# A change to a kernel

A Trainium2 kernel in raw Bass. Each change is traced through the code before it is run; then its result is given, and at the end why.

## The inputs

From the reference program:

~~~python
D_MODEL = 1024
BATCH = 1
SEQ = 1024
DEPTH = 1
CHUNK = 64
Q_BLOCK = 128
SGU_CHUNK = 128
HEAD_DIM = 64
D_ATTN = D_MODEL // 2
N_ATTN_HEADS = D_ATTN // HEAD_DIM
D_SGU = D_MODEL // 2
SGU_GROUP_DIM = 64
N_SGU_GROUPS = D_SGU // SGU_GROUP_DIM
D_MIX = D_ATTN + D_SGU
D_IN = 3 * D_ATTN + N_ATTN_HEADS + 2 * D_SGU
D_FF = -(-8 * D_MODEL // (3 * 256)) * 256
EPS = 1e-6
CTX_LEN = 256
GRID_W = 64
N_HEADS = 16
N_KV_HEADS = 4
GROUP = N_HEADS // N_KV_HEADS
HEAD_DIM_2 = D_MODEL // N_HEADS
ATTN_WIDTH = N_HEADS * HEAD_DIM_2
KV_WIDTH = N_KV_HEADS * HEAD_DIM_2
WINDOW = 128
ROPE_BASE = 10000.0
CONV_WIDTH = D_MODEL
CONV_SIZE = 3
N_EXPERTS = 16
EXPERT_FF = D_MODEL
CAPACITY_FACTOR = 2
N_MOD = 6
IN_WIDTH = ATTN_WIDTH + 2 * KV_WIDTH + 3 * CONV_WIDTH + 2 * D_MODEL
NEG_INF = -1e30
_drawn_inputs = setup_inputs
def setup_inputs(seed=0):
    out = dict(first_inputs(seed))
    for name, value in second_inputs(seed + 1).items():
        if name != "x":
            out[name + "_2"] = value
    return out
def setup_inputs(seed=0):
    import zlib
    import numpy as np
    out = dict(_drawn_inputs(seed))
    spreads = {}
    factors = {'sgu_ln_g': 4.874,
     'sgu_ln_b': 8.0,
     'ctx_2': 20.699,
     'b_mod_2': 3.038,
     'norm1_g_2': 7.39,
     'attn_sink_2': 8.0,
     'norm2_g_2': 51.621,
     'final_norm_g_2': 7.518,
     'c_ctx_2': 5.181,
     'w_proj_attn_2': 3.121}
    for name, (base, spread) in spreads.items():
        noise = np.random.default_rng([zlib.crc32(name.encode()), seed]).standard_normal(out[name].shape)
        drawn = base * np.exp(spread * noise) if base else spread * noise
        out[name] = jnp.asarray(drawn.astype(out[name].dtype))
    for name, factor in factors.items():
        out[name] = (out[name] * factor).astype(out[name].dtype)
    return out
~~~

## The kernel

This version passes the check below. Parts that the changes do not touch are left out, as marked.

~~~python
from contextlib import ExitStack
import numpy as np
import concourse.bass as bass
from concourse import mybir
F32 = mybir.dt.float32
F32R = mybir.dt.float32r
U32 = mybir.dt.uint32
ALU = mybir.AluOpType
ACT = mybir.ActivationFunctionType
AX = mybir.AxisListType
KB = 256
EPS = 1e-6
NEG = -1.0e30
NT = 8
SLAB = 204
AR0 = 48
SHARED = {
    "pe_once": "f_acc vec_turned kc_acc ws_turned sg_acc top_turned top_reversed",
    "act_once": "act_in kc_out_a ws_out_a sink_exp",
    "dve_once": "setup_bs setup_vec gate gate_c kc_out_v ws_masked ws_out_v zb_clear rows_sum rows_gain "
                "softmax lg_shifted top top_idf top_taken chosen idx_out "
                "cx_scaled cx_shifted xt2_scaled x2_last",
    "pool_once": "xt2 gu_sum h_out",
    "rows_dma": "rows_in xrows_in", "grow_dma": "sqrow_a crows_in", "sqrow_dma": "sqrow_b grow_in", "x1_dma": "x1_back cx_in",
    "scaled_a": "at_scaled_a zu_scaled_a",
    "scaled_v": "x_scaled at_scaled_v zu_scaled_v xt1_scaled xt1_diff_v",
    "scaled_p": "at_scaled_p xt1_diff_p",
    "high": "x_high at_high zu_high xn2_high h_high md_high o2_high y_high m2_high xe_high hb_high",
    "low": "x_low at_low zu_low xn2_low h_low o2_low y_low m2_low hb_low xe_low md_low",
    "s_acc": "s1_acc s2_acc", "s_max": "s1_max s2_max", "s_exp": "s1_exp s2_exp",
    "p_turned": "p1_turned p2_turned", "p_out_a": "p1_out_a p2_out_a", "p_out_v": "p1_out_v p2_out_v",
    "o_acc": "o1_acc o2_acc", "o_out": "o1_out o2_out",
    "out_a": "q1_out_a v1_out_a v2_out_a z_out b_out u_out g_out dn_s1 dn_neg",
    "out_v": "q1_out_v v1_out_v v2_out_v f_out",
    "pe_route": "lg_acc lg_turned hx2_turned aff_turned", "act_route": "lg_out lg_exp act_table hx2_out_a",
    "dve_route": "hx2 hx2_out_v x3_gated x3_half~",
    "load1": "x_in1 e_raw2 h_in1", "load2": "x_in2 e_raw3 h_in2", "load3": "x_in3 e_raw4 h_in3", "load4": "x_in4 e_raw5 h_in4",
    "load5": "x_in5 e_raw6 h_in5", "load6": "x_in6 e_raw7 h_in6", "load7": "x_in7 e_raw8 h_in7",
    "load8": "cb_in0 e_raw9 wd_in0", "load9": "cb_in1 e_raw10 wd_in1",
# ... lines 40 to 46 stand in the diff
class Marks:
    def __init__(self, new_sem):
        self.new_sem, self.sems, self.count, self.value = new_sem, {}, {}, {}
    def sem(self, name):
        name = SEM_OF.get(name, name)
        if name not in self.sems:
            self.sems[name] = self.new_sem("s_" + name.strip("~"))
        return self.sems[name]
    def counted(self, name):
        return self.count.get(SEM_OF.get(name, name), 0)
    def again(self):
        self.count = {}
class Unsent:
    def then_inc(self, sem, by):
        return self
class Engine:
    def __init__(self, name, e, marks):
        self.name, self.e, self.marks, self.seen = name, e, marks, {}
        self.turn, self.freed, self.kept = 0, [None] * 8, ()
    def did(self, name, *key):
        return self._counted(name, key, 1)
    def landed(self, name, *key):
        return self._counted(name, key, 16)
    def named(self, name, *key):
        self.marks.value[(name, *key)] = self.marks.counted(name)
    def _counted(self, name, key, by):
        m = self.marks
        m.count[SEM_OF.get(name, name)] = m.counted(name) + by
        m.value[(name, *key)] = m.value[(name,)] = m.counted(name)
        return m.sem(name), by
    def wait_ge(self, name, *key):
        m = self.marks
        if self.e is None:
            return
        value = m.value[(name, *key)] if key or name[-1] != "~" else m.counted(name)
        sem = m.sem(name)
        if self.seen.get(sem.name, 0) < value:
            self.e.wait_ge(sem, value)
            self.seen[sem.name] = value
# ... lines 86 to 97 left out
        return Unsent() if self.e is None else self.e.matmul(o, l, r, start=first, stop=last, **k)
# ... lines 99 to 107 left out
        return Unsent() if self.e is None else self.e.scalar_tensor_tensor(out=o, in0=a, scalar=s, in1=b, op0=op0, op1=op1)
# ... lines 109 to 128 left out
    def max(self, o, i):
        return Unsent() if self.e is None else self.e.max(o, i)
# ... lines 131 to 134 left out
    def dma_start(self, o, i):
        return Unsent() if self.e is None else self.e.dma_start(o, i)
    def dma_add(self, o, i):
        return Unsent() if self.e is None else self.e.dma_start(o, i, accum_op=ALU.add)
    def indirect_dma_start(self, *a, **k):
        return Unsent() if self.e is None else self.e.indirect_dma_start(*a, **k)
def shaped(v, dims):
    if len(dims) == 2:
        return v.rearrange("p (a b) -> p a b", b=dims[1])
    if len(dims) == 3:
        return v.rearrange("p (a b c) -> p a b c", b=dims[1], c=dims[2])
    return v
# ... lines 147 to 160 left out
):
    ctx = ExitStack()
    with ctx:
# ... lines 164 to 172 left out
        rows_dram = nc.dram_tensor("rows_scratch", [2, 6144], F32, kind="Internal").ap()
# ... lines 174 to 177 left out
        def piece(kb, n, dt):
            at_ = (int(kb * KB), n, dt)
            if at_ not in pieces:
                assert at_[0] + n <= SLAB * KB, (kb, n)
                pieces[at_] = nc.alloc_sbuf_tensor_at(f"m{len(pieces)}", [128, n], dt, offset=base + 4 * at_[0])
            return pieces[at_][:]
# ... lines 184 to 189 left out
        def sm(*dims):
# ... lines 191 to 194 left out
            return shaped(v, dims)
        def ar(kb, *dims):
            return shaped(piece(AR0 + kb, int(np.prod(dims)), F32), dims)
        def rr(kb, *dims):
            return shaped(piece(AR0 + kb, int(np.prod(dims)), F32R), dims)
# ... lines 200 to 204 left out
        WT = []
# ... lines 206 to 232 left out
        W_GU = len(WT)
        for c in range(22):
            pair(w_gate_up[0], c * 128, 2816 + c * 128)
        W_K2 = len(WT)
# ... lines 237 to 267 left out
        def w_raw(n):
            _, nk, cols_, _ = WT[n]
            return piece(8 * (n % 2), 2048, F32)[:, 0:nk * cols_].rearrange("p (k n) -> p k n", n=cols_)
        def w_split(n):
            _, nk, cols_, _ = WT[n]
            kb = 16 + 16 * (n % 2) if n < W_O2 + 2 else AR0 + 88 + 16 * (n - W_O2 - 2)
            s, lo = piece(kb, 4096, F32R), 2048 if nk * cols_ > 1024 else 1024
            return tuple(s[:, o:o + nk * cols_].rearrange("p (k n) -> p k n", n=cols_) for o in (0, lo))
        def w_load(sp, n):
            parts, nk, cols_, _ = WT[n]
            if n >= 2:
                sp.wait_ge("w_low", n - 2)
            for place, src in parts:
                sp.dma_start(place(w_raw(n)), src).then_inc(*sp.landed(f"w_raw{n % 2}", n))
        def w_high(act, n):
            if n >= W_END:
                return
            _, nk, cols_, gain = WT[n]
# ... lines 286 to 298 left out
        def w_low(dve, n):
            if n >= W_END:
                return
            _, nk, cols_, gain = WT[n]
# ... lines 303 to 305 left out
                dve.tensor_tensor(L, v, H.bitcast(F32), ALU.subtract).then_inc(*dve.did("w_low", n))
# ... lines 307 to 340 left out
        def turn4(pe, src, k0, m, sem, key, freed_by):
            b = pe.bank(*freed_by)
            bank_of[(sem, *key)] = b
            for k in range(m):
                t = pe.transpose(PS[:, b, tile128(k)], src[:, tile128(k0 + k)], ident)
# ... lines 346 to 350 left out
        def square(act, src, acc, sem, *key, junk=None):
            act.wait_ge("act_junk~")
            act.activation(sil[0] if junk is None else junk, src, ACT.Square, accum_out=acc).then_inc(*act.did("act_junk~", sem, *key))
# ... lines 354 to 384 left out
        def setup_sp(sp):
            for i in range(NT):
                sp.dma_start(X[:, i, :], x[0, tile128(i), :]).then_inc(*sp.landed(f"x_in{i}", "x"))
            w_load(sp, 0)
            w_load(sp, 1)
# ... lines 390 to 492 left out
        def in_sp(sp):
            for n in range(W_V, W_V + 2):
                w_load(sp, n)
            cb_load(sp, 0)
            cb_load(sp, 1)
            for n in range(W_QK[1], W_Z + 1):
                w_load(sp, n)
            cb_load(sp, 2)
            w_load(sp, W_Z + 1)
            cb_load(sp, 3)
            w_load(sp, W_Z + 2)
            w_load(sp, W_Z + 3)
# ... lines 505 to 508 left out
            w_load(sp, W_O)
# ... lines 510 to 564 left out
        S1 = [[ar(80 + 8 * j + 4 * a, 1024) for a in range(2)] for j in range(2)]
# ... lines 566 to 596 left out
        def turn1(pe, s, c):
# ... lines 598 to 603 left out
            for j in range(m):
                a, k = divmod(f + j, i + 1)
                pe.wait_ge("s1_exp", s, a)
                t = pe.transpose(PS[:, b, tile128(j)], S1[s % 2][a][:, tile128(k)], ident)
# ... lines 608 to 680 left out
        def exp1(act, s, a):
# ... lines 682 to 684 left out
            v = S1[s % 2][a][:, 0:n]
# ... lines 686 to 708 left out
        def max1(dve, s):
# ... lines 710 to 712 left out
            for a in range(2):
# ... lines 714 to 718 left out
                dve.tensor_tensor_reduce(out=S1[s % 2][a][:, 0:n], in0=scores(b[0])[:, 0:n] if len(b) > 1 else PS[:, b[0], 0:n],
# ... lines 720 to 908 left out
        def merge_sp(sp):
            for n in range(W_O + 1, W_GU + 1):
                w_load(sp, n)
# ... lines 912 to 934 left out
        def merge_act(act):
# ... lines 936 to 947 left out
            for c in range(2):
                w_high(act, W_O + c + 2)
                if c:
                    for P in "P1 P2 P6 P7".split():
# ... lines 952 to 961 left out
        def merge_dve(dve):
# ... lines 963 to 981 left out
            for c in range(2):
                w_low(dve, W_O + c + 2)
                if c:
                    for P in "P1 P2 P6 P7".split():
# ... lines 986 to 1089 left out
        GU_ORDER = "P1 P6 P2 P7 P5 P4 P3".split()
        GU_B = {"P1": "B11", "P2": "B21", "P3": "B22", "P4": "T4", "P5": "T1", "P6": "T2", "P7": "T3"}
        XN = {T: (rr(kb, 4, 512), rr(kb + 8, 4, 512)) for T, kb in (
            ("B11", 32), ("B21", 48), ("B22", 0), ("T1", 16), ("T2", 64), ("T3", 80), ("T4", 128))}
        ffn_row = ar(128, 1024)
        t2 = [ar(132 + 2 * i, 512) for i in range(4)]
        S_of = {S: ar(144 + 2 * n, 4, 128) for n, S in enumerate(("S1", "S2", "S3", "S4"))}
        ho = [ar(112, 1024), ar(116, 1024)]
        u2, u3 = ar(124, 512), ar(126, 512)
        def xn_source(T, i):
            a, b = half512(0), half512(1)
            return {"B11": x1[:, i, a], "B21": x1[:, i, b], "B22": x1[:, i + 4, b], "T1": x1[:, i, a],
                    "T3": x1[:, i + 4, a], "T2": t2[i], "T4": x1[:, i, b]}[T]
        def xn_ready(T, i):
            if T[0] == "B":
                return "xt1_scaled", i + 4 * (T == "B22")
            return ("xt1_diff_v", i) if T == "T1" else ("xt1_diff_p", T, i)
# ... lines 1107 to 1116 left out
        def xn_diff_pool(pool, T, i):
            a, b = half512(0), half512(1)
            pool.wait_ge("xt1_diff_v", i)
            if T == "T3":
# ... lines 1121 to 1141 left out
        def gu_source(c, P):
            v = w_raw(W_GU + c)
            return {"P1": v[:, 0:4, 0:128], "P2": v[:, 4:8, 0:128], "P4": v[:, 4:8, 128:256], "P6": S_of["S2"],
                    "P7": S_of["S3"], "P5": S_of["S1"], "P3": S_of["S4"]}[P]
        def gu_split(c, P):
            n = (7 * c + GU_ORDER.index(P)) % 8
            kb = 16 + 16 * ((W_O + n // 4) % 2) + 4 * (n % 4)
            return tuple(piece(kb + a, 512, F32R).rearrange("p (k n) -> p k n", n=128) for a in (0, 2))
        def gu_high(act, c, P):
            if c == 22:
                return
            m = 7 * c + GU_ORDER.index(P)
            act.wait_ge(f"w_raw{(W_GU + c) % 2}", W_GU + c)
            if P in ("P6", "P7", "P5", "P3"):
                act.wait_ge("gu_sum", c, {"P6": "S2", "P7": "S3", "P5": "S1", "P3": "S4"}[P])
# ... lines 1157 to 1160 left out
            act.activation(gu_split(c, P)[0], gu_source(c, P), ACT.Copy).then_inc(*act.did("w_high", W_GU + c, P))
        def gu_low(dve, c, P):
# ... lines 1163 to 1165 left out
            dve.wait_ge("w_high", W_GU + c, P)
            dve.tensor_tensor(L, gu_source(c, P), H.bitcast(F32), ALU.subtract).then_inc(*dve.did("w_low", W_GU + c, P))
            if P == "P3":
                dve.named("w_low", W_GU + c)
        def gu_sums(pool, c):
            if c == 22:
                return
            v = w_raw(W_GU + c)
            a11, a12, a21, a22 = (v[:, k:k + 4, n:n + 128] for n in (0, 128) for k in (0, 4))
            pool.wait_ge(f"w_raw{(W_GU + c) % 2}", W_GU + c)
            for S, P, a, b, op in (("S1", "P5", a21, a22, ALU.add), ("S2", "P6", S_of["S1"], a11, ALU.subtract),
                                   ("S3", "P7", a11, a21, ALU.subtract), ("S4", "P3", a12, S_of["S2"], ALU.subtract)):
                if c:
                    pool.wait_ge("w_low", W_GU + c - 1, P)
                if S == "S2":
                    pool.wait_ge("gu_sum", c, "S1")
                if S == "S4":
                    pool.wait_ge("gu_sum", c, "S2")
                pool.tensor_tensor(S_of[S], a, b, op).then_inc(*pool.did("gu_sum", c, S))
        def gu_product(pe, c, P):
            H, L = gu_split(c, P)
            Bh, Bl = XN[GU_B[P]]
            if P == "P2":
                bank_of["gu_acc", c, P] = bank_of["gu_acc", c, "P1"]
# ... lines 1190 to 1193 left out
            else:
                bank_of["gu_acc", c, P] = pe.bank(*{"P1": ("gu_silu", c, 0), "P6": ("gu_up", c, "U2"), "P7": ("gu_up", c, "U3"),
                                                    "P5": ("gu_up", c, "C12"), "P4": ("gu_up", c, "C21")}[P])
            pe.wait_ge("w_low", W_GU + c, P)
# ... lines 1198 to 1202 left out
            if c == 21 and P in ("P5", "P3"):
                w_done[W_GU + 20 + (P == "P3")] = ("gu_acc", c, P)
        def gu_s1(c):
            return ar(120, 512) if c else sil[1]
        def gu_first(act, c):
            act.wait_ge("gu_acc", c, "P1")
            if c:
                act.wait_ge("gu_up", c - 1, "U2")
            act.activation(gu_s1(c), ps("gu_acc", c, "P1"), ACT.Copy).then_inc(*act.did("gu_silu", c, "s1"))
# ... lines 1212 to 1233 left out
        def gu_c21(dve, c):
            dve.wait_ge("gu_acc", c, "P4")
            dve.tensor_tensor(ho[c % 2][:, 0:512], u3, ps("gu_acc", c, "P4"), ALU.subtract).then_inc(*dve.did("gu_up", c, "C21"))
# ... lines 1237 to 1257 left out
        cx = shaped(piece(16, 2048, F32), (2, 1024))
        cA1row, csh1row, A1row, sh1row = piece(24, 1024, F32), piece(28, 1024, F32), ar(68, 1024), ar(72, 1024)
# ... lines 1260 to 1264 left out
        DN_ORDER = "P1 P2 P5 P6 P7 P4 P3".split()
        hs = [tuple(rr(32 + 4 * j + a, 512) for a in (0, 2)) for j in range(4)]
        ws = [tuple(rr(48 + 4 * j + a, 512) for a in (0, 2)) for j in range(4)]
        h_all, w_all = ar(96, 8, 512), [ar(144, 4, 512), shaped(piece(0, 2048, F32), (4, 512))]
# ... lines 1269 to 1271 left out
            return w_all[j // 4][:, j % 4:j % 4 + m, :]
        h_slot = [h_all[:, j, :] for j in range(8)]
        w_slot = [w_all[j // 4][:, j % 4, :] for j in range(8)]
        t_all, s_all = ar(64, 11, 512), ar(112, 11, 512)
        dU2, dU3 = ar(134, 4, 512), ar(86, 4, 512)
        H_RING = [(P, t, b) for P, b in (("P1", "A11"), ("P2", "A12"), ("P7", "A11"), ("P4", "A22")) for t in range(11)]
        W_RING = [(P, t, b) for P, b in (("P1", "B11"), ("P2", "B21"), ("P7", "B22")) for t in range(11)]
        CHUNKS = [(0, 4), (4, 4), (8, 3)]
        def ring_slot(j):
            return (j if j < 22 else j + 2) % 8
        def ring_before(j):
            users = [i for i in range(j) if ring_slot(i) == ring_slot(j)]
            return users[-1] if users else None
        H_AT = {(P, t): j for j, (P, t, b) in enumerate(H_RING)}
        W_AT = {(P, t): j for j, (P, t, b) in enumerate(W_RING)}
        def dn_step(P, t):
            return 11 * DN_ORDER.index(P) + t
        def h_block(b, t0, nt):
            r0 = 128 * (t0 + 11 * (b[2] == "2"))
            return h_dram[r0:r0 + 128 * nt, half512(int(b[1]) - 1)]
        def w_block(b, t0, nt):
            r0 = 128 * (t0 + 11 * (b[1] == "2"))
            return w_down[0][r0:r0 + 128 * nt, half512(int(b[2]) - 1)]
        def blocks(v):
            return v.rearrange("(t p) n -> p t n", p=128)
        def h_ring_load(sp, j):
            (P, t, b), s_ = H_RING[j], ring_slot(j)
            c = t + 11 * (b[2] == "2")
            sp.wait_ge(f"h_st{c % 2}", c)
            if ring_before(j) is not None:
                sp.wait_ge("h_low", dn_step(*H_RING[ring_before(j)][0:2]), "A")
            sp.dma_start(h_slot[s_], h_block(b, t, 1)).then_inc(*sp.landed(f"h_in{s_}", "d", j))
        def w_ring_load(sp, j):
            (P, t, b), s_ = W_RING[j], ring_slot(j)
            if ring_before(j) is not None:
                P_, t_, _ = W_RING[ring_before(j)]
                sp.wait_ge("h_low", dn_step(P_, t_), "B")
                if P_ == "P1":
                    sp.wait_ge("x2_half", "T1", t_ // 4)
# ... lines 1311 to 1322 stand in the diff
            else:
                sp.wait_ge("h_low", dn_step("P7", 10), "B")
            sp.dma_start(w_slot[t % 4], w_block("B22", t, 1)).then_inc(*sp.landed(f"wd_in{t % 4}", "last", t))
        def ffn_sp(sp):
            w_load(sp, W_GU + 1)
            w_load(sp, W_GU + 2)
# ... lines 1329 to 1335 stand in the diff
            sp.wait_ge("rows_st")
            sp.wait_ge("w_low", W_GU + 21)
            for t in range(8):
                h_ring_load(sp, t)
                w_ring_load(sp, t)
        def down_sp(sp):
            sp.wait_ge("gu_acc", 21, "P7")
            sp.dma_start(t_all, blocks(w_block("B12", 0, 11))).then_inc(*sp.landed("ct_in"))
            for j in range(8, 10):
                h_ring_load(sp, j)
                w_ring_load(sp, j)
            sp.wait_ge("gu_acc", 21, "P4")
# ... lines 1348 to 1378 stand in the diff
            sp.wait_ge("h_low", 76, "B")
            sp.dma_start(sinT, sin_t).then_inc(*sp.landed("cs_in"))
            sp.wait_ge("md_turned", "x", 4, 4)
            sp.wait_ge("h2_sum", 1, 3)
            sp.dma_start(cosT, cos_t).then_inc(*sp.landed("cs_in"))
        def ffn_pe(pe):
            for i in range(4):
                turn_xn(pe, "B11", i)
                turn_xn(pe, "B21", i)
            for i in range(4):
                turn_xn(pe, "B22", i)
            gu_product(pe, 0, "P1")
            for i in range(4):
                turn_xn(pe, "T1", i)
            gu_product(pe, 0, "P2")
            for i in range(4):
                turn_xn(pe, "T3", i)
            for i in range(4):
                turn_xn(pe, "T2", i)
            gu_product(pe, 0, "P7")
            gu_product(pe, 0, "P5")
            for i in range(4):
                turn_xn(pe, "T4", i)
            for P in "P6 P4 P3".split():
                gu_product(pe, 0, P)
            for c in range(1, 22):
                for P in GU_ORDER:
                    gu_product(pe, c, P)
                for m in mod_done(c - 1):
                    mod_sum_pe(pe, m)
        DN_TAKEN = {"P1": "dn_s1", "P2": "C11", "P5": "C22", "P6": "U2", "P7": "U3", "P4": "C21", "P3": "C12"}
        def dn_bank(P, i):
            return i + 4 * (P in ("P5", "P3"))
        def down_pe(pe):
            for P in DN_ORDER:
                added = P in ("P2", "P3")
                for t in range(11):
                    n = dn_step(P, t)
                    (ah, al), (bh, bl) = hs[n % 4], ws[n % 4]
                    pe.wait_ge("h_low", n, "B")
                    for i in range(4):
                        b = dn_bank(P, i)
                        if t == 0:
                            pe.take(b, *(("dn_s1", i) if P == "P1" else ("x2_half", DN_TAKEN[P], i)))
                        mm3(pe, PS[:, b, :], (ah[:, tile128(i)], al[:, tile128(i)]), (bh, bl), t == 0 and not added, t == 10,
                            **(dict(skip_group_check=True) if added else {})).then_inc(*pe.did("dn_acc", n, i))
                    if P == "P3" and 2 <= t < 6:
                        _, a, k0 = md_parts[t - 2]
# ... lines 1427 to 1430 left out
        def ffn_act(act):
# ... lines 1432 to 1435 left out
            for P in "P5 P4 P3".split():
# ... lines 1437 to 1440 left out
            for i in range(4):
                xn_high(act, "T1", i)
            gu_silu0(act, 0)
            for T in "T3 T2 T4".split():
# ... lines 1445 to 1449 left out
            for c in range(22):
                if c:
                    gu_first(act, c)
                gu_high(act, c + 1, "P1")
# ... lines 1454 to 1456 left out
                for P in "P2 P7 P5 P4 P3".split():
# ... lines 1458 to 1464 left out
        def added(S, t):
            c = t // 4
            if S in ("T2", "T4", "S4"):
                return f"dn_add_{S[0]}{'0bc'[c]}", S, c
            return "x2_half", S, c
        def dn_source(n, x):
            P, t = DN_ORDER[n // 11], n % 11
            if x == "A":
                if P in ("P5", "P6", "P3"):
                    return s_all[:, t, :], added({"P5": "S1", "P6": "S2", "P3": "S4"}[P], t)
                j = H_AT[P, t]
                return h_slot[ring_slot(j)], added("S3", t) if P == "P7" else (f"h_in{ring_slot(j)}", "d", j)
            if P in ("P5", "P6", "P4"):
                return t_all[:, t, :], added({"P5": "T1", "P6": "T2", "P4": "T4"}[P], t)
            if P == "P3":
                return w_slot[t % 4], (f"wd_in{t % 4}", "last", t)
            j = W_AT[P, t]
            return w_slot[ring_slot(j)], added("T3", t) if P == "P7" else (f"wd_in{ring_slot(j)}", "d", j)
        def dn_highs(act, n):
            for x, ring in (("A", hs), ("B", ws)):
                v, ready = dn_source(n, x)
                act.wait_ge(*ready)
                if n >= 4:
                    act.wait_ge("dn_acc", n - 4, 3)
                else:
                    act.wait_ge("gu_acc", 21, "P1" if x == "A" else "P2")
                if x == "B" and n >= 66:
                    act.activation(ring[n % 4][0], v, ACT.Copy, scale=-1.0).then_inc(*act.did("h_high", n, x))
                else:
                    act.activation(ring[n % 4][0], v, ACT.Copy).then_inc(*act.did("h_high", n, x))
        def dn_lows(dve, n):
            for x, ring in (("A", hs), ("B", ws)):
                H, L = ring[n % 4]
                dve.wait_ge("h_high", n, x)
                if x == "B" and n >= 66:
                    dve.scalar_tensor_tensor(L, dn_source(n, x)[0], -1.0, H.bitcast(F32), ALU.mult, ALU.subtract).then_inc(
                        *dve.did("h_low", n, x))
                else:
                    dve.tensor_tensor(L, dn_source(n, x)[0], H.bitcast(F32), ALU.subtract).then_inc(*dve.did("h_low", n, x))
        def ring_rows(at_, P, ring, sem, c):
            t0, m = CHUNKS[c]
            js = [at_[P, t0 + a] for a in range(m)]
# ... lines 1507 to 1513 stand in the diff
                ready.append(("ct_in",))
            elif S == "S1":
                out_, a, b, op, ready = sv, sv, aside, ALU.add, []
            elif S == "S2":
                out_, a, b, op, ready = sv, aside, sv, ALU.subtract, [("h_low", dn_step("P5", t0 + m - 1), "A")]
            else:
                v, ready = ring_rows(H_AT, "P7", h_ring, "h_in", c) if S == "S3" else ring_rows(W_AT, "P7", w_ring, "wd_in", c)
                out_, a, b, op = v, v, aside, ALU.subtract
# ... lines 1522 to 1528 stand in the diff
            v = t_all[:, t0:t0 + m, :]
            act.wait_ge("h_low", dn_step("P6", t0 + m - 1), "B")
            act.activation(v, v, ACT.Copy, scale=-1.0).then_inc(*act.did("dn_neg", "T4", c))
        SQ_ORDER = [(0, i) for i in range(4)] + [(1, i) for i in range(4, 8)] + [(0, i) for i in range(4, 8)] + [(1, i) for i in range(4)]
        SQ_READY = {(0, 0): "C11", (1, 4): "C22", (0, 4): "C21", (1, 0): "C12"}
        def sq_buf(c, i):
            return x2_sq[SQ_ORDER.index((c, i)) % 2]
        def dn_squares(act, c, tiles):
            for i in tiles:
                q = SQ_ORDER.index((c, i))
                act.wait_ge("x2_half", SQ_READY[c, i // 4 * 4], i % 4)
                if q >= 2:
                    act.wait_ge("h2_sum", *SQ_ORDER[q - 2])
                square(act, x2[:, i, half512(c)], ssq[:, i, c:c + 1], "x2", i, c, junk=sq_buf(c, i))
        def down_act(act):
            for n in range(4, 77):
# ... lines 1545 to 1551 stand in the diff
                        act.wait_ge("dn_acc", 10, i)
                        act.activation(dU2[:, i, :], PS[:, i, :], ACT.Copy).then_inc(*act.did("dn_s1", i))
                if n in (26, 28):
                    dn_squares(act, 0, (n - 26, n - 25))
                if n == 36:
                    act.wait_ge("cx_in")
                    for a in range(2):
                        for z in range(2):
                            square(act, cx[:, a, half512(z)], ssqc[:, a, z:z + 1], "cx", a, z, junk=ar(94, 512))
                if n == 38:
                    root_of(act, ssumc, "cx")
                if n in (63, 65):
                    dn_squares(act, 1, (n - 59, n - 58))
                if n == 70:
                    dn_squares(act, 0, range(4, 8))
                if n == 71:
                    h2_root(act, 1)
                if n >= 73:
                    md_high(act, *md_parts[n - 73], hch)
        def ffn_dve(dve):
            inverse_of(dve, ssum[:, 0:4], rs8[:, 0:4], "x1", 0)
            xt1_scale(dve, 0)
            xt1_scale(dve, 1)
            x1_mean(dve, 1)
            xt1_scale(dve, 2)
            xt1_scale(dve, 3)
            inverse_of(dve, ssum[:, 4:8], rs8[:, 4:8], "x1", 1)
            for i in range(4):
                xn_low(dve, "B11", i)
                xn_low(dve, "B21", i)
                xt1_scale(dve, 4 + i)
                xn_diff_dve(dve, i)
            for P in "P5 P4 P3".split():
                gu_low(dve, 0, P)
            for T in "B22 T1 T3 T2 T4".split():
                for i in range(4):
                    xn_low(dve, T, i)
            for c in range(22):
                qs = mod_at(c)
                gu_u2(dve, c)
                for P in "P1 P6 P2".split():
# ... lines 1593 to 1599 left out
                gu_low(dve, c + 1, "P4")
# ... lines 1601 to 1636 left out
        def dn_result(dve, what):
            for i in range(4):
                if what == "C11":
                    dve.wait_ge("dn_acc", dn_step("P2", 10), i)
                    dve.wait_ge("x1_back", "first")
                    xs = x2[:, i, half512(0)]
                    dve.tensor_tensor(xs, PS[:, i, :], xs, ALU.add).then_inc(*dve.did("x2_half", "C11", i))
                elif what == "U2":
                    dve.wait_ge("dn_acc", dn_step("P6", 10), i)
                    dve.wait_ge("dn_s1", i)
                    dve.tensor_tensor(dU2[:, i, :], dU2[:, i, :], PS[:, i, :], ALU.subtract).then_inc(*dve.did("x2_half", "U2", i))
                elif what == "U2_in":
                    dve.wait_ge("x2_half", "U2", i)
                    dve.wait_ge("x1_back", "second")
                    xs = x2[:, i, half512(1)]
                    dve.tensor_tensor(xs, xs, dU2[:, i, :], ALU.add).then_inc(*dve.did("x2_half", "U2_in", i))
                elif what == "U3":
                    dve.wait_ge("dn_acc", dn_step("P7", 10), i)
                    dve.wait_ge("x2_half", "U2", i)
                    dve.tensor_tensor(dU3[:, i, :], PS[:, i, :], dU2[:, i, :], ALU.add).then_inc(*dve.did("x2_half", "U3", i))
                elif what == "U3_in":
                    dve.wait_ge("x2_half", "U3", i)
                    dve.wait_ge("x1_back", "last")
                    xs = x2[:, i + 4, half512(1)]
                    dve.tensor_tensor(xs, xs, dU3[:, i, :], ALU.add).then_inc(*dve.did("x2_half", "U3_in", i))
                elif what == "U3_in0":
                    dve.wait_ge("x2_half", "U3", i)
                    dve.wait_ge("x1_back", "last")
                    xs = x2[:, i + 4, half512(0)]
                    dve.tensor_tensor(xs, xs, dU3[:, i, :], ALU.add).then_inc(*dve.did("x2_half", "U3_in0", i))
                elif what == "C22":
                    dve.wait_ge("x2_half", "U3_in", i)
                    xs = x2[:, i + 4, half512(1)]
                    dve.wait_ge("dn_acc", dn_step("P5", 10), i)
                    dve.tensor_tensor(xs, xs, PS[:, i + 4, :], ALU.subtract).then_inc(*dve.did("x2_half", "C22", i))
                elif what == "C21":
                    dve.wait_ge("x2_half", "U3_in0", i)
                    xs = x2[:, i + 4, half512(0)]
                    dve.wait_ge("dn_acc", dn_step("P4", 10), i)
                    dve.tensor_tensor(xs, PS[:, i, :], xs, ALU.add).then_inc(*dve.did("x2_half", "C21", i))
                else:
                    dve.wait_ge("x2_half", "U2_in", i)
                    xs = x2[:, i, half512(1)]
# ... lines 1680 to 1687 stand in the diff
                if n in sums:
                    dn_sum(dve, *sums[n])
                if n in results:
                    dn_result(dve, results[n])
                if n in (27, 29):
                    h2_sum(dve, 0, n - 27)
                    h2_sum(dve, 0, n - 26)
                if n == 37:
                    dve.wait_ge("act_junk~", "cx", 1, 1)
                    dve.tensor_tensor(ssumc, ssqc[:, :, 0], ssqc[:, :, 1], ALU.add).then_inc(*dve.did("dve_order~"))
                    mean_of(dve, ssumc, 1024, "cx")
                if n == 39:
                    inverse_of(dve, ssumc, rsc, "cx")
                    dve.wait_ge("rstd", "cx")
                    dve.wait_ge("crows_in")
                    for a in range(2):
                        dve.scalar_tensor_tensor(cx[:, a, :], cx[:, a, :], rsc[:, a:a + 1], cA1row, ALU.mult, ALU.mult).then_inc(
                            *dve.did("cx_scaled", a))
                if n in (40, 41):
# ... lines 1707 to 1713 stand in the diff
                    h2_sum(dve, 1, n - 59)
                if n == 70:
                    for i in range(4, 8):
                        h2_sum(dve, 0, i)
                    h2_mean(dve, 1)
                if n == 72:
                    h2_inverse(dve, 1)
                    modulate_dve(dve, 4)
                if n >= 73:
                    md_low(dve, *md_parts[n - 73], hch, hcl)
                if n in (74, 76):
                    modulate_dve(dve, n // 2 - 32)
        def row_load(pool, dst, j, c, sem):
            src = rows_dram[j:j + 1, 1024 * c:1024 * c + 1024]
            pool.dma_start(dst, src.partition_broadcast(128).rearrange("p a n -> p (a n)")).then_inc(*pool.landed(sem))
        def ffn_pool(pool):
            for i in range(4):
                xn_diff_pool(pool, "T3", i)
                xn_diff_pool(pool, "T2", i)
            for i in range(4):
                xn_diff_pool(pool, "T4", i)
            for c in range(22):
                gu_sums(pool, c + 1)
                gu_gated(pool, c)
                for m in mod_done(c - 1):
                    mod_store_pool(pool, m)
                if c == 18:
                    rows_pool_in(pool)
                if c == 20:
                    rows_pool_out(pool)
            pool.wait_ge("gu_acc", 21, "P3")
            pool.wait_ge("x1_st0")
            pool.wait_ge("x1_st1")
            pool.wait_ge("h_out", 21, 1)
            pool.dma_start(sqA, rows_dram[1, 2048:2560].partition_broadcast(128)).then_inc(*pool.landed("sqrow_a"))
        def dn_add(pool, S, c):
            t0, m = CHUNKS[c]
            if S == "T2":
                pool.wait_ge("h_low", dn_step("P5", t0 + m - 1), "B")
                v, src = t_all[:, t0:t0 + m, :], w_block("B22", t0, m)
            elif S == "T4":
                pool.wait_ge("dn_neg", "T4", c)
                v, src = t_all[:, t0:t0 + m, :], w_block("B21", t0, m)
            else:
                pool.wait_ge("h_low", dn_step("P6", t0 + m - 1), "A")
                v, src = s_all[:, t0:t0 + m, :], h_block("A12", t0, m)
            event = added(S, t0)
            pool.dma_add(v, blocks(src)).then_inc(*pool.landed(*event))
        def down_pool(pool):
# ... lines 1763 to 1783 left out
            pool.wait_ge("x2_half", "U3", 3)
            pool.dma_start(sqB, rows_dram[1, 2560:3072].partition_broadcast(128)).then_inc(*pool.landed("sqrow_b"))
            pool.wait_ge("h_low", dn_step("P4", 10), "B")
# ... lines 1787 to 1803 left out
        def modulate_dve(dve, i):
            dve.wait_ge("rstd", "h2", i // 4)
            dve.wait_ge("xrows_in")
            q = X_ORDER.index(i)
            if q == 1:
                dve.wait_ge("w_low", W_K2)
# ... lines 1810 to 1820 left out
        def md_high(act, what, i, k0, hi):
            act.wait_ge("md_turned", what, i, k0)
            if what == "c":
                act.wait_ge("x2_half", "C21", 3)
# ... lines 1825 to 1884 left out
        def second_sp(sp):
            sp.wait_ge("md_turned", "x", 3, 4)
            for n in range(W_Q2, W_CV + 1):
                w_load(sp, n)
        def kc_pe(pe, mt):
            H, L = w_split(W_K2)
# ... lines 1891 to 1893 left out
            pe.wait_ge("w_low", W_K2)
# ... lines 1895 to 1897 left out
        def v2_pe(pe, n):
            H, L = w_split(W_V2)
            hi, lo, j, _ = v2_tile(n)
# ... lines 1901 to 1910 left out
        def k2_pe(pe, t, ready):
            pe.wait_ge("md_low", ready)
            feat_group(pe, W_K2, t[1], t[2], hrhs, "rope_acc", t, ("rope_in", *t))
# ... lines 1914 to 1939 left out
        def v2_evacuate(e, n):
            _, _, j, dst = v2_tile(n)
# ... lines 1942 to 2042 left out
        def conv_sp(sp):
            for n in range(W_CV + 1, W_G + 1):
                w_load(sp, n)
# ... lines 2046 to 2117 left out
        S2 = [[ar(32 + 5 * i + 2.5 * a, 640) for a in range(2)] for i in range(3)]
        PT2 = [piece(24 + 16 * a, 2048, F32).rearrange("p (k n) -> p k n", n=512) for a in range(2)]
        PT5 = piece(4, 1024, F32).rearrange("p (a n) -> p a n", n=512)
        on = sil
# ... lines 2122 to 2134 left out
        def mix_sp(sp):
            for n in range(W_G + 1, W_PA + 1):
                w_load(sp, n)
# ... lines 2138 to 2152 left out
        def turn2(pe, s, c):
# ... lines 2154 to 2157 left out
            for n, (a, k) in enumerate([(c, k) for k in range(4)] if c < 2 else [(0, 4), (1, 4)]):
                pe.wait_ge("s2_exp", s, a)
                t = pe.transpose(PS[:, b, tile128(n)], S2[s % 3][a][:, tile128(k)], ident)
# ... lines 2161 to 2240 left out
        def exp2(act, s, a):
# ... lines 2242 to 2246 left out
            v = S2[s % 3][a][:, 0:128 * len(keys2(i))]
# ... lines 2248 to 2273 left out
        def max2(dve, s):
            i, pr, j, heads = step2(s)
            n = 128 * len(keys2(i))
            for a in range(2):
# ... lines 2278 to 2282 left out
                dve.tensor_tensor_reduce(out=S2[s % 3][a][:, 0:n], in0=scores(2 * a)[:, 0:n], in1=(amask if i else amask0)[:, 0:n],
# ... lines 2284 to 2303 left out
        def mix_dve(dve):
            dve.wait_ge("y_st0")
# ... lines 2306 to 2329 left out
        def mix_pool(pool):
            for s in range(NS2):
# ... lines 2332 to 2336 left out
                if s % 4 == 3:
# ... lines 2338 to 2340 left out
                    pool.wait_ge("y_st1")
# ... lines 2342 to 2352 left out
        def gate_load(sp, n):
            if n >= 32:
                return
            src = (sa_dram, sc_dram)[n // 16]
# ... lines 2357 to 2364 left out
            sp.dma_start(gl[n % 4], src[tile128(n % 16 // 2), half512(n % 2)]).then_inc(*sp.landed(f"gl{n % 4}", n))
        def proj_sp(sp):
            w_load(sp, W_PA + 1)
            w_load(sp, W_PA + 2)
            for n in range(4):
                gate_load(sp, n)
            for n in range(32):
                if n < 16 and n % 2 == 0:
                    w_load(sp, W_PA + n // 2 + 3)
                if n in (16, 20):
                    w_load(sp, W_PC + n // 4 - 1)
# ... lines 2376 to 2439 left out
        def proj_pool(pool):
# ... lines 2441 to 2443 left out
            pool.wait_ge("y_st0")
            pool.wait_ge("y_st1")
# ... lines 2446 to 2448 left out
            for dst, c in ((g1row, 2), (g2row, 5), (A2row, 4), (sh2row, 3)):
                src = rows_dram[0:1, 1024 * c:1024 * c + 1024]
                pool.dma_start(dst, src.partition_broadcast(128).rearrange("p a n -> p (a n)")).then_inc(*pool.landed("grows_in"))
# ... lines 2452 to 2485 left out
        def out2_sp(sp):
            for n in range(W_O2 + 1, W_END):
                w_load(sp, n)
# ... lines 2489 to 2627 left out
        e_names = ["w_raw1", "w_raw0"] + [f"e_raw{j}" for j in range(2, NR)]
        e_split_places = [32, 16, AR0 + 48, AR0 + 88]
        def e_raw(n):
            return piece(e_places[n % NR], 2048, F32).rearrange("p (k n) -> p k n", n=1024)
        def e_split(n):
            if n == 190:
                return piece(e_places[9], 2048, F32R).rearrange("p (k n) -> p k n", n=1024), piece(
# ... lines 2635 to 2637 left out
            s = piece(e_split_places[n % 4], 4096, F32R)
# ... lines 2639 to 2698 left out
        def router_dve(dve):
            for r_ in range(16):
                v8 = vals[0:32, 8 * r_:8 * r_ + 8]
                i8 = idx[0:32, 8 * r_:8 * r_ + 8].bitcast(U32)
                if r_:
                    dve.wait_ge("top", r_ - 1)
                    src = affT[0:32]
                else:
                    dve.wait_ge("aff_turned", 3)
                    src = ps("aff_turned")[0:32, :]
                dve.max(v8, src).then_inc(*dve.did("dve_order~"))
                dve.wait_ge("dve_order~")
                dve.max_index(i8, v8, src).then_inc(*dve.did("dve_order~"))
                if r_ < 15:
                    dve.wait_ge("dve_order~")
                    dve.match_replace(affT[0:32], v8, src, -1.0).then_inc(*dve.did("top", r_))
# ... lines 2715 to 3021 left out
        def _(eng):
            run_sp(Engine("SP", eng, marks))
        @block.gpsimd
        def _(eng):
            run_pool(Engine("POOL", eng, marks))
        @block.scalar
        def _(eng):
            run_act(Engine("ACT", eng, marks))
        @block.vector
        def _(eng):
            run_dve(Engine("DVE", eng, marks))
        @block.tensor
        def _(eng):
# ... lines 3035 to 3069 left out
~~~

## The check

Each version is built for the chip and then run in the instruction-level simulator with its race detector on. The run must end, and the outputs must be finite and agree with the reference within bounds. A version can fail by a data race, a semaphore race, a deadlock, NaN or inf, wrong values, a read of memory that it has not written, or a refusal by the build. The simulator fills memory that was never written with NaN and refuses most reads of bytes that still belong to an earlier tile.

## Change 1, to the kernel above

~~~diff
--- before.py
+++ after.py
@@ -40,7 +40,7 @@
     "load0": "x_in0 h_in0", "load10": "cs_in ws_in wd_in2", "mod0": "mod_raw0 wd_in3", "mod1": "mod_raw1 wd_in4", "ln_dma": "ln_in wd_in5",
     "xast0": "xa_st0 dn_add_T0", "xast1": "xa_st1 dn_add_Tb", "xast2": "xa_st2 dn_add_Tc",
     "xhst0": "xh_st0 dn_add_S0", "xhst1": "xh_st1 dn_add_Sb", "xhst2": "xh_st2 dn_add_Sc",
-    "x_dma": "wd_in6", "y_dma": "wd_in7", "st0": "y_st0 h_st0", "st1": "y_st1 h_st1",
+    "w_raw1": "w_raw1 aside1", "x_dma": "wd_in6", "y_dma": "wd_in7", "st0": "y_st0 h_st0", "st1": "y_st1 h_st1",
     "x_row_sums": "x1_half x2_half", "rope_step": "rope_swap rope_cos",
 }
 SEM_OF = {event: sem for sem, events in SHARED.items() for event in events.split()}
@@ -1311,12 +1311,25 @@
             sp.dma_start(w_slot[s_], w_block(b, t, 1)).then_inc(*sp.landed(f"wd_in{s_}", "d", j))
         ASIDE = [("S1", 0), ("S1", 1), ("S1", 2), ("S3", 0), ("S2", 0), ("S2", 1), ("S2", 2), ("T3", 0),
                  ("S3", 1), ("T3", 1), ("S3", 2), ("T3", 2)]
+        SUM_AT = {("T1", 0): 4, ("T1", 1): 5, ("T1", 2): 11, ("S1", 0): 13, ("S1", 1): 17, ("S1", 2): 21, ("S3", 0): 25,
+                  ("S2", 0): 28, ("S2", 1): 31, ("S2", 2): 34, ("T3", 0): 38, ("S3", 1): 42, ("T3", 1): 43,
+                  ("S3", 2): 49, ("T3", 2): 51}
+        places_aside = [dU3, shaped(piece(8, 2048, F32), (4, 512))]
         def aside_load(sp, S, c):
             n, (t0, m) = ASIDE.index((S, c)), CHUNKS[c]
-            if n:
-                sp.wait_ge("x2_half", *ASIDE[n - 1])
+            if n >= 2:
+                sp.wait_ge("x2_half", *ASIDE[n - 2])
+            if n == 1:
+                sp.wait_ge("w_low", W_GU + 20)
             src = w_block("B12", t0, m) if S == "T3" else h_block({"S1": "A22", "S2": "A11", "S3": "A21"}[S], t0, m)
-            sp.dma_start(dU3[:, 0:m, :], blocks(src)).then_inc(*sp.landed("cs_raw", S, c))
+            sp.dma_start(places_aside[n % 2][:, 0:m, :], blocks(src)).then_inc(*sp.landed(f"aside{n % 2}", S, c))
+        def h_free(j):
+            return dn_step(*H_RING[ring_before(j)][0:2])
+        def w_free(j):
+            P, t, _ = W_RING[ring_before(j)]
+            return max(dn_step(P, t), SUM_AT["T1", t // 4] if P == "P1" else 0)
+        def aside_free(n):
+            return SUM_AT[ASIDE[n - 2]] if n >= 2 else (6, 10)[n]
         def w_last_load(sp, t):
             if t >= 4:
                 sp.wait_ge("h_low", dn_step("P3", t - 4), "B")
@@ -1329,7 +1342,7 @@
             mod_load(sp, 0)
             mod_load(sp, 1)
             for c in range(1, 22):
-                if c < 21:
+                if c < 20:
                     w_load(sp, W_GU + c + 2)
                 for q in mod_at(c):
                     mod_load(sp, q + 2)
@@ -1348,31 +1361,22 @@
             sp.wait_ge("gu_up", 21, "C12")
             sp.wait_ge("h_st0", 20)
             sp.wait_ge("h_st1", 21)
-            sp.dma_start(s_all, blocks(h_block("A21", 0, 11))).then_inc(*sp.landed("cs_raw"))
-            for j in range(10, 24):
-                if j in (14, 22):
-                    aside_load(sp, "S1", (14, 22).index(j))
-                h_ring_load(sp, j)
-                w_ring_load(sp, j)
-            aside_load(sp, "S1", 2)
-            for j in range(24, 30):
-                h_ring_load(sp, j)
-                w_ring_load(sp, j)
-            aside_load(sp, "S3", 0)
-            for c in range(3):
-                aside_load(sp, "S2", c)
-            aside_load(sp, "T3", 0)
-            aside_load(sp, "S3", 1)
-            aside_load(sp, "T3", 1)
-            aside_load(sp, "S3", 2)
-            for j in range(30, 33):
-                h_ring_load(sp, j)
-                w_ring_load(sp, j)
-            aside_load(sp, "T3", 2)
-            for t in range(11):
-                h_ring_load(sp, H_AT["P4", t])
-            for t in range(4):
-                w_last_load(sp, t)
+            sp.dma_start(s_all, blocks(h_block("A21", 0, 11))).then_inc(*sp.landed("aside0"))
+            for n in range(66):
+                for k in range(12):
+                    if aside_free(k) == n:
+                        aside_load(sp, *ASIDE[k])
+                for j in range(10, 44):
+                    if h_free(j) == n:
+                        h_ring_load(sp, j)
+                    if j < 33 and w_free(j) == n:
+                        w_ring_load(sp, j)
+                if n == SUM_AT["T3", 2]:
+                    sp.wait_ge("x2_half", "T3", 2)
+                    w_load(sp, W_K2)
+                if n == 54:
+                    for t in range(4):
+                        w_last_load(sp, t)
             w_load(sp, W_V2)
             for t in range(4, 11):
                 w_last_load(sp, t)
@@ -1507,7 +1511,9 @@
             return ring(ring_slot(js[0]), m), [(f"{sem}{ring_slot(j)}", "d", j) for j in js]
         def dn_sum(dve, S, c):
             t0, m = CHUNKS[c]
-            sv, tv, aside = s_all[:, t0:t0 + m, :], t_all[:, t0:t0 + m, :], dU3[:, 0:m, :]
+            sv, tv, aside = s_all[:, t0:t0 + m, :], t_all[:, t0:t0 + m, :], None
+            if S != "T1":
+                aside = places_aside[ASIDE.index((S, c)) % 2][:, 0:m, :]
             if S == "T1":
                 v, ready = ring_rows(W_AT, "P1", w_ring, "wd_in", c)
                 out_, a, b, op = tv, v, tv, ALU.subtract
@@ -1522,7 +1528,7 @@
             for event in ready:
                 dve.wait_ge(*event)
             if S != "T1":
-                dve.wait_ge("cs_raw", S, c)
+                dve.wait_ge(f"aside{ASIDE.index((S, c)) % 2}", S, c)
             dve.tensor_tensor(out_, a, b, op).then_inc(*dve.did("x2_half", S, c))
         def dn_negate(act, c):
             t0, m = CHUNKS[c]
@@ -1545,7 +1551,7 @@
                 dn_highs(act, n)
                 if n in (38, 42, 45):
                     dn_negate(act, (38, 42, 45).index(n))
-                if n == 50:
+                if n == 57:
                     w_high(act, W_K2)
                 if n == 13:
                     for i in range(4):
@@ -1680,8 +1686,7 @@
                     dve.wait_ge("dn_acc", 76, i)
                     dve.tensor_tensor(xs, xs, PS[:, i + 4, :], ALU.subtract).then_inc(*dve.did("x2_half", "C12", i))
         def down_dve(dve):
-            sums = {4: ("T1", 0), 5: ("T1", 1), 11: ("T1", 2), 13: ("S1", 0), 17: ("S1", 1), 21: ("S1", 2), 25: ("S3", 0),
-                    29: ("S2", 0), 32: ("S2", 1), 35: ("S2", 2), 39: ("T3", 0), 42: ("S3", 1), 45: ("T3", 1), 48: ("S3", 2), 51: ("T3", 2)}
+            sums = {n: what for what, n in SUM_AT.items()}
             results = {24: "C11", 46: "U2", 48: "U2_in", 57: "U3", 58: "U3_in", 59: "C22", 62: "U3_in0", 68: "C21"}
             for n in range(4, 77):
                 dn_lows(dve, n)
@@ -1707,7 +1712,7 @@
                     a = n - 40
                     dve.wait_ge("cx_scaled", a)
                     dve.tensor_tensor(cx[:, a, :], cx[:, a, :], csh1row, ALU.add).then_inc(*dve.did("cx_shifted", a))
-                if n == 50:
+                if n == 57:
                     w_low(dve, W_K2)
                 if n in (64, 66):
                     h2_sum(dve, 1, n - 60)
~~~

### Trace

1. Hunks in order.
- SHARED gains `"w_raw1": "w_raw1 aside1"`, so aside1 counts on w_raw1's semaphore.
- `SUM_AT`, two `places_aside` (dU3 and `piece(8, 2048, F32)`), a rewritten `aside_load`, and `h_free`, `w_free`, `aside_free`.
- `ffn_sp`: `c < 21` becomes `c < 20`.
- `down_sp`: the hand order of loads becomes a loop over n; s_all lands on aside0; W_K2 loads at n = 51.
- `dn_sum`: reads and waits for the place by parity.
- `down_act`, `down_dve`: W_K2's split moves from n = 50 to 57; `sums` comes from SUM_AT.

2. Which weights lie in piece(8)? `w_raw(n)` is `piece(8 * (n % 2), ...)`. W_GU+21 must be in piece 0, since `sp.wait_ge("w_low", W_GU + 21)` stands before the first ring loads, and w_slot 4..7 are `piece(0, 2048, F32)`. So W_GU+20 and W_K2 = W_GU+22 are odd and lie in piece(8). The key (2048, 2048, F32) is the one w_raw already uses, so no space is added.

3. Is W_K2 really out of piece(8) while asides use it? With `c < 20` the last trip is c = 19, loading W_GU+21. W_GU+22 is W_K2 and is no longer loaded there. The single load left is `w_load(sp, W_K2)` at n = 51. Nothing loads it twice and no gate/up weight is lost.

4. Can aside 1 overwrite W_GU+20 while it is read? `if n == 1: sp.wait_ge("w_low", W_GU + 20)`. That event is named after P3's low part. P3 depends on S4, and each other Pool sum feeds a product whose low part DVE also makes. SP has moreover already waited for W_GU+21, through the same semaphore in DVE order. Between the old load at c = 20 and step 50 piece(8) held W_K2, so no other resident of that span fits there.

5. Asides by hand. `aside_free` gives k = 0..11 at n = 6, 10, 13, 17, 21, 25, 28, 31, 34, 38, 42, 43. Their sums run at 13, 17, 21, 25, 28, 31, 34, 38, 42, 43, 49, 51. Each load precedes its sum by at least four steps. Aside 2 waits for S1,0, which DVE finishes after its lows of step 13; aside 11 waits for T3,1 at 43. Both use the place of the aside two earlier, which that wait frees.

6. Semaphore values. aside0: s_all makes 16, S1,0 makes 32, and both may be in flight. The DMA page warns about two DMAs sharing one semaphore. Here the first wait is for 32, the full total of both, and no third aside0 DMA is issued before x2_half of S1,0, which follows that wait. Later ones are one at a time: S1,2 at 48, S2,0 at 64. S1,1 reads s_all blocks 4..7 and waits only on aside1, but DVE has passed aside0 ≥ 32 at step 13. aside1 starts after W_GU+20 has landed and been consumed; W_K2 is added only after `sp.wait_ge("x2_half", "T3", 2)`. SP issues all DMAs on that semaphore, and with these waits between the uses its value order is fixed.

7. Does every ring load still appear? h_free for j = 10..21 is 2..13. For 22..27 it is 16..21. Slots 6 and 7 skip a turn, so j = 28, 29 have users 14, 15 and are loaded at n = 14, 15. Then 30..32 go at 44..46 and 33..43 at 47..57. All are below 66. w_free: 10, 11 at 4; 12, 13 at 5; 14 at 6; 15 at 7; 16..19 at 11; 20, 21 at 12, 13; 22..27 at 16..21; 28, 29 at 14, 15; 30..32 at 44..46. All 23 appear once, with their waits still inside `w_ring_load`.

8. Can SP stall in a cycle? At n = 11, w 16..18 wait for T1,2, which DVE does after step 11. That needs w 8..10 (10 issued at 4) and data for steps up to 11 (h 11 at n = 3, w 11 at 4). Step 16 needs w 16, issued after step 11. At 25 aside 5 waits S3,0, which needs h 22..25, issued at 16..19, and aside 3 from 17. At 46 h 32 and w 32 are issued; S3,2 at 49 and T3,2 at 51 need them and asides from 42 and 43. No sum depends on a load placed at or after its own n.

9. Do consumers meet their sums on time? ACT's highs of step 22 need S1,0 (13), 26 needs S1,1 (17), 30 S1,2 (21). P6 steps 33, 37, 41 need S2 at 28, 31, 34. P7 steps 44, 48, 52 need S3 at 25, 42, 49 and T3 at 38, 43, 51. DVE performs a sum after lows of that n and before lows n+1, so ACT waiting in highs 52 does not block step 51. S2's own waits are lows of P5 at 25, 29, 32, all at or before 28, 31, 34. Those waits also cover the in-place overwrite of S1 values, since lows follow highs.

10. dU3's other use: U3 writes it at 57, after S3,2 read it at 49; its wait for `dn_acc` of P7,10 covers that read, since PE had waited for `h_low` of step 54. Aside 0 at n = 6 has no new wait, but SP has passed `gu_acc` 21 P7 and P4, releasing T3's XN region (80..96, covering 86..94). The cx junk at ar(94) begins where dU3 ends.

11. Removed order: w_last_load 0..3 now comes at n = 54, before h 41..43. Each still waits for `h_low` of P7,10, which is 54, the last use of w_slot 0..2 and later than that of slot 3. h 41..43 go at 55..57 and are needed at 63..65. W_V2 into piece(0) follows all of them; slots 4..7 were last used by P7 steps 48..51.

12. W_K2 at 57: ACT waits for w_raw1 keyed W_K2, loaded by SP at 51. SP gets there from h 37 (low of 51) and T3,2; neither depends on step 57. The destination is piece(32), clear of cx (16..24) and its rows (24..32). Its first printed consumer is `dve.wait_ge("w_low", W_K2)` at modulate 74, later than 57. Lines 286 to 298 of w_high are left out.

13. Names and scope: `aside = None` for T1 is never used, as T1's branch sets a and b from v and tv, and its wait is skipped. dU3 is defined before places_aside. The aside's DMA shape is [128, m, 512] on both sides, and its h_dram source is covered by the h_st0 and h_st1 waits. The total of semaphores is in left-out lines; aside0 adds at most one name.

14. Weighing: no fault found. The riskiest access is the aside DMA into piece(8), shared with W_GU+20 and W_K2; `sp.wait_ge("w_low", W_GU + 20)` closes its start and `sp.wait_ge("x2_half", "T3", 2)` its end. What is left is unseen lines, the semaphore total first. The forecast is a pass.

Verdict before the run: it passes the check (chance of passing: 87 in 100).

### Result

The version passed the check. It also gave the right result on a Trainium2 chip.

## Why change 1 passed

A near version failed with a data race:

~~~text
RaceCondition: Single-core race (core 0)
WRITE(m104_153) without proper synchronization with prior op READ(m104_153) which is DVE instruction #1007, but this WRITE is only synchronized with DVE instructions through #1005. The current op is SDMA packets on HWDGE queue of SP (qSPDynamicHW) engines 0,1,2,3,4,5,6,7,8,9,10,11,12,13,14,15 (#211 on engine 0).
Prior Instruction I-7882 : DVE TensorTensor wait:S[s_w_raw1]>=592 out=[dt.float32@m98_147_set:[[2048, 128], [1, 1536]]] in=[dt.float32@m98_147_set:[[2048, 128], [1, 1536]], dt.float32@m104_153_set:[[2048, 128], [1, 1536]]] op=AluOpType.subtract  update:S[s_x_row_sums]++1
[cut]
~~~

From that version to this one:

~~~diff
--- before.py
+++ after.py
@@ -1373,4 +1373,5 @@
                         w_ring_load(sp, j)
                 if n == SUM_AT["T3", 2]:
+                    sp.wait_ge("x2_half", "T3", 2)
                     w_load(sp, W_K2)
                 if n == 54:
~~~

The easiest place to break is the start of W_K2's load. Its raw buffer is `piece(8, 2048, F32)`, which is now also the odd place for asides. The last odd aside is `("T3", 2)`, index 11 in `ASIDE`, and DVE reads it in the sum of step 51. `w_load` waits only for `w_low` of W_GU+20, which was met long before.

The near version lacked only `sp.wait_ge("x2_half", "T3", 2)`. Its last wait before the load was then `h_ring_load` of j = 37 at n = 51, for the "A" low of step 51. The "B" low and the sum follow on DVE. That fits "only synchronized with DVE instructions through #1005" against a read at #1007: A, B, sum (the numbering of A and B is inferred). The message names the pair: a DVE subtract over 3 × 512 = 1536 elements, waiting on s_w_raw1, reading m104_153, against an SP DMA write there. An in-place subtract of a three-block chunk with an odd aside can only be T3,2.

The deciding rule comes from the code and the message: a DMA may not refill a buffer that a compute engine such as DVE reads until the last such read's completion has been waited for. The added wait names that reader's own event.

The trace in hindsight. The forecast was right. Step 14 decided it, by naming `sp.wait_ge("x2_half", "T3", 2)` as what closes the end of the aside's use of piece(8); step 6 had named the same wait, but only for the order of counts on aside1's semaphore. Step 12 rested in part on left-out lines (the body of `w_high`, `X_ORDER`), and step 13 left the total of semaphores open; the pass settles those for the simulator, and the right result on the chip is reported separately.

To carry over. When a buffer gets a second use ahead of a prefetch, check that the prefetch waits for the last read of that second use or for a later compute instruction of the reading engine; a wait on an earlier instruction of the same engine step leaves that read uncovered.
